# A change to a kernel

A Trainium2 kernel in Tile for eight cores. Each change is traced through the code before it is run; then its result is given, and at the end why.

## The inputs

From the reference program:

~~~python
D_MODEL = 1024
BATCH = 1
SEQ = 256
DEPTH = 2
N_MIXERS = 2
N_GDN_LAYERS = (DEPTH + 1) // 2
N_SB_LAYERS = DEPTH // 2
GDN_HEAD_DIM = 128
GDN_QK_HEADS = D_MODEL // 128
GDN_V_HEADS = 2 * GDN_QK_HEADS
GDN_KEY_DIM = GDN_QK_HEADS * GDN_HEAD_DIM
GDN_VAL_DIM = GDN_V_HEADS * GDN_HEAD_DIM
GDN_CONV_K = 4
GDN_CONV_DIM = 2 * GDN_KEY_DIM + GDN_VAL_DIM
GDN_IN_DIM = GDN_CONV_DIM + GDN_VAL_DIM + 2 * GDN_V_HEADS
GDN_CHUNK = 64
SB_HEAD_DIM = 128
SB_HEADS = D_MODEL // SB_HEAD_DIM
SB_DIM = SB_HEADS * SB_HEAD_DIM
SB_BLOCK = 128
FF_DIM = 7 * D_MODEL // 2
N_EXPERTS = 8
TOP_K = 2
DEEPNORM_ALPHA = (2.0 * DEPTH) ** 0.25
DEEPNORM_BETA = (8.0 * DEPTH) ** -0.25
LN_EPS = 1e-5
RMS_EPS = 1e-6
kernel_name = 'hybrid_gdn_stickbreak_moe_deepnorm'
~~~

The reference program's inputs, by name, type and shape, before any split over the cores:

~~~text
x: bfloat16 [1, 256, 1024]
gdn_w_in: bfloat16 [1, 1024, 6176]
gdn_conv_w: bfloat16 [1, 4, 4096]
gdn_a_log: bfloat16 [1, 16]
gdn_dt_bias: bfloat16 [1, 16]
gdn_norm_w: bfloat16 [1, 128]
gdn_w_out: bfloat16 [1, 2048, 1024]
sb_w_in: bfloat16 [1, 1024, 3072]
sb_w_out: bfloat16 [1, 1024, 1024]
ffn_w_gate: bfloat16 [1, 1024, 3584]
ffn_w_up: bfloat16 [1, 1024, 3584]
ffn_w_down: bfloat16 [1, 3584, 1024]
moe_router: bfloat16 [1, 1024, 8]
moe_w_gate: bfloat16 [1, 8, 1024, 3584]
moe_w_up: bfloat16 [1, 8, 1024, 3584]
moe_w_down: bfloat16 [1, 8, 3584, 1024]
ln_g: bfloat16 [2, 2, 1024]
ln_b: bfloat16 [2, 2, 1024]
~~~

## The kernel

This version passes the check below.

~~~python
from contextlib import ExitStack
import ml_dtypes
import numpy as np
import concourse.bass as bass
import concourse.tile as tile
from concourse import mybir
ALL = ("core_a", "core_b", "hbm")
GROUPS = [list(range(8))]
BF = mybir.dt.bfloat16
F32 = mybir.dt.float32
I32 = mybir.dt.int32
ACT = mybir.ActivationFunctionType
OP = mybir.AluOpType
ALPHA = 4.0 ** 0.25
LN_EPS = 1e-5
RMS_EPS = 1e-6
CAP = 96
CAP2 = 80
FC = 112
SLOT = 24576
LNEXP, SILU = "natural_log_exp_and_others", "silu_and_others"
def input_shard_spec():
    return {
        "ffn_w_gate": (None, None, ALL),
        "ffn_w_up": (None, None, ALL),
        "ffn_w_down": (None, ALL, None),
        "gdn_w_out": (None, ALL, None),
        "sb_w_out": (None, ALL, None),
        "moe_w_gate": (None, ALL, None, None),
        "moe_w_up": (None, ALL, None, None),
        "moe_w_down": (None, ALL, None, None),
    }
def _constants():
    i = np.arange(128)
    r, c = i[:, None], i[None, :]
    cols = [
        (r == c),
        np.ones((128, 128)),
        (r <= c),
        np.ones((128, 128)),
        (r < c),
        -1.0 * (r >= c),
        -1e30 * (r >= c),
    ]
    for m in (1, 2, 4, 8, 16, 32, 64):
        cols.append(-(((c // m) % 2 == 1) & (r // m == c // m - 1)).astype(np.float64))
    return np.concatenate([np.asarray(x, np.float64) for x in cols], axis=1).astype(ml_dtypes.bfloat16)
def kernel(tc: tile.TileContext, ins: dict, outs: list) -> None:
    nc = tc.nc
    out = outs[0]
    V, S, G, T = nc.vector, nc.scalar, nc.gpsimd, nc.tensor
    pid_sp = nc.sync.partition_id()
    pid_act = nc.scalar.partition_id()
    pid_g = nc.gpsimd.partition_id()
    pid_v = nc.vector.partition_id()
    const_dram = nc.inline_tensor(_constants(), name="kconst")
    with ExitStack() as st, ExitStack() as ph:
        cp = st.enter_context(tc.sbuf_pool(name="cp", bufs=1))
        wp = st.enter_context(tc.sbuf_pool(name="wp", bufs=1))
        cm = st.enter_context(tc.sbuf_pool(name="cm", bufs=1))
        ap_ = ph.enter_context(tc.sbuf_pool(name="ph_g", bufs=1))
        def phase(name):
            ph.close()
            return ph.enter_context(tc.sbuf_pool(name=f"ph_{name}", bufs=1, reuse_waits="tile"))
        ps = st.enter_context(tc.psum_pool(name="ps", bufs=8))
        def bank(shape, dt=F32, name="bk"):
            return ps.tile(shape, dt, name=name, tag="bk")
        def wtile(slot, off, shape, name):
            return wp.tile(shape, BF, name=name, offset=slot * SLOT + off)
        def table(name):
            tc.keep_in_program_order(S.preload_act_table_set(name))
        consts = cp.tile([128, 14 * 128], BF, name="consts")
        nc.sync.dma_start(out=consts[:, 0:512], in_=const_dram[:, 0:512])
        ident, ones, uincl, _, ustrict, nlincl, negm = (consts[:, 128 * n:128 * n + 128] for n in range(7))
        xr = wtile(3, 0, [128, 2, 1024], "xr")
        for t in range(2):
            nc.sync.dma_start(out=xr[:, t], in_=ins["x"][0, t * 128:(t + 1) * 128, :])
        w_in = ins["gdn_w_in"][0].rearrange("(k p) f -> p k f", p=128)
        wk = wtile(4, 0, [128, 8, 128], "wk")
        wq = wtile(4, 2048, [128, 8, 128], "wq")
        wv = wtile(4, 4096, [128, 8, 256], "wv")
        wz = wtile(4, 8192, [128, 8, 256], "wz")
        wo = wtile(4, 12288, [128, 2, 1024], "wo")
        wab = cp.tile([128, 8, 4], BF, name="wab")
        rows = cp.tile([1, 4], BF, name="rows")
        cwa = cp.tile([8, 128], BF, name="cwa")
        cwb = cp.tile([9, 128], BF, name="cwb")
        cwd = ins["gdn_conv_w"][0]
        nc.sync.dma_start(out=wk[:], in_=w_in[:, :, bass.ds(pid_sp * 128 + 1024, 128)])
        S.dma_start(out=cwa[0:4], in_=cwd[:, bass.ds(pid_act * 128 + 1024, 128)])
        S.dma_start(out=rows[:, 0:2], in_=ins["gdn_a_log"][:, bass.ds(pid_act * 2, 2)])
        S.dma_start(out=rows[:, 2:4], in_=ins["gdn_dt_bias"][:, bass.ds(pid_act * 2, 2)])
        S.dma_start(out=cwa[4:8], in_=cwd[:, bass.ds(pid_act * 128, 128)])
        G.dma_start(out=cwb[0:4], in_=cwd[:, bass.ds(pid_g * 256 + 2048, 128)])
        G.dma_start(out=cwb[4:8], in_=cwd[:, bass.ds(pid_g * 256 + 2176, 128)])
        G.dma_start(out=cwb[8:9], in_=ins["gdn_norm_w"][:, :])
        nc.sync.dma_start(out=wab[:, :, 0:2], in_=w_in[:, :, bass.ds(pid_sp * 2 + 6144, 2)])
        nc.sync.dma_start(out=wab[:, :, 2:4], in_=w_in[:, :, bass.ds(pid_sp * 2 + 6160, 2)])
        nc.sync.dma_start(out=wq[:], in_=w_in[:, :, bass.ds(pid_sp * 128, 128)])
        nc.sync.dma_start(out=wv[:], in_=w_in[:, :, bass.ds(pid_sp * 256 + 2048, 256)])
        nc.sync.dma_start(out=consts[:, 512:], in_=const_dram[:, 512:])
        nc.sync.dma_start(out=wz[:], in_=w_in[:, :, bass.ds(pid_sp * 256 + 4096, 256)])
        lnr = cp.tile([64, 128], BF, name="lnr")
        nc.sync.dma_start(out=lnr[0:32], in_=ins["ln_g"].rearrange("i j (c p) -> (i j c) p", p=128))
        nc.sync.dma_start(out=lnr[32:64], in_=ins["ln_b"].rearrange("i j (c p) -> (i j c) p", p=128))
        nc.sync.dma_start(out=wo[:], in_=ins["gdn_w_out"][0].rearrange("(k p) d -> p k d", p=128))
        fg = wtile(5, 0, [128, 8, 448], "fg")
        fu = wtile(5, 7168, [128, 8, 448], "fu")
        fd = wtile(5, 14336, [FC, 4, 1024], "fd")
        nc.sync.dma_start(out=fg[:], in_=ins["ffn_w_gate"][0].rearrange("(k p) f -> p k f", p=128))
        nc.sync.dma_start(out=fu[:], in_=ins["ffn_w_up"][0].rearrange("(k p) f -> p k f", p=128))
        nc.sync.dma_start(out=fd[:], in_=ins["ffn_w_down"][0].rearrange("(m p) d -> p m d", p=FC))
        sw = ins["sb_w_in"][0].rearrange("(k p) f -> p k f", p=128)
        swq = wtile(4, 16384, [128, 8, 128], "swq")
        swk = wtile(4, 18432, [128, 8, 128], "swk")
        swv = wtile(4, 20480, [128, 8, 128], "swv")
        swo = wtile(4, 22528, [128, 1024], "swo")
        rt = cp.tile([128, 8, 8], BF, name="rt")
        def load_sb():
            nc.sync.dma_start(out=swk[:], in_=sw[:, :, bass.ds(pid_sp * 128 + 1024, 128)])
            nc.sync.dma_start(out=swq[:], in_=sw[:, :, bass.ds(pid_sp * 128, 128)])
            nc.sync.dma_start(out=swv[:], in_=sw[:, :, bass.ds(pid_sp * 128 + 2048, 128)])
            nc.sync.dma_start(out=swo[:], in_=ins["sb_w_out"][0])
            nc.sync.dma_start(out=rt[:], in_=ins["moe_router"][0].rearrange("(k p) e -> p k e", p=128))
        mwg = ins["moe_w_gate"][0, 0].rearrange("(k p) f -> p k f", p=128)
        mwu = ins["moe_w_up"][0, 0].rearrange("(k p) f -> p k f", p=128)
        mwd = ins["moe_w_down"][0, 0].rearrange("(m p) d -> p m d", p=128)
        order = [0, 1, 2, 3, 5, 4, 6]
        mw = {}
        def load_moe(i, gate=None, slot=None, tag=""):
            s = order[i] % 6 if slot is None else slot
            g = wtile(s, 0, [128, 8, 512], f"mg{tag}{i}")
            u = wtile(s, 8192, [128, 8, 512], f"mu{tag}{i}")
            d = wtile(s, 16384, [128, 4, 1024], f"md{tag}{i}")
            dm = [nc.sync.dma_start(out=g[:], in_=mwg[:, :, i * 512:(i + 1) * 512]),
                  nc.sync.dma_start(out=u[:], in_=mwu[:, :, i * 512:(i + 1) * 512]),
                  nc.sync.dma_start(out=d[:], in_=mwd[:, 4 * i:4 * i + 4])]
            if gate is not None:
                for x in dm:
                    tc.add_manual_dep(x.ins, gate.ins.name, mybir.DependencyInfo(
                        mybir.DependencyClass.Sync, mybir.DependencyReason.DATA), reason="pace")
            mw[i] = (g, u, d)
        epsr = cp.tile([128, 2], F32, name="epsr")
        V.memset(epsr[:, 0:1], RMS_EPS)
        V.memset(epsr[:, 1:2], LN_EPS)
        table(LNEXP)
        def rsqrt(dst, src, eps, scale=1.0):
            S.activation(dst, src, ACT.Ln, bias=epsr[:, eps:eps + 1], scale=scale)
            return S.activation(dst, dst, ACT.Exp, scale=-0.5)
        def silu(dst, src):
            return S.activation(dst, src, ACT.Silu)
        def warm(src, n):
            pw_ = bank([128, 512], F32, "warm")
            for _ in range(n):
                T.matmul(pw_[:, 0:src.shape[1]], src[:, 0:128], src, start=True, stop=True)
            return pw_
        wz0 = wtile(3, 21504, [128, 512], "wz0")
        V.memset(wz0[:], 0.0)
        warm(wz0[:], 8)
        xT = wtile(3, 4096, [128, 8, 256], "xT")
        for t in range(2):
            pt = bank([128, 8, 128], BF, "pt")
            for k in range(8):
                T.transpose(pt[:, k], xr[:, t, k * 128:(k + 1) * 128], ident)
            V.tensor_copy(xT[:, 0:4, t * 128:(t + 1) * 128], pt[:, 0:4])
            S.copy(xT[:, 4:8, t * 128:(t + 1) * 128], pt[:, 4:8])
        pad = ap_.tile([128, 4, 259], BF, name="pad")
        G.memset(pad[:, :, 0:3], 0.0)
        cv = ap_.tile([128, 2, 256], F32, name="cv")
        se = ap_.tile([128, 2, 256], F32, name="se")
        vT = ap_.tile([128, 2, 256], BF, name="vT")
        convs = ((wk, 0), (wq, 0), (wv, 0), (wv, 128))
        cwt = cp.tile([128, 17], F32, name="cwt")
        diag = wtile(3, 17408, [128, 16, 128], "diag")
        def proj(n):
            w, o = convs[n]
            pp = bank([128, 256], F32, "pp")
            for k in range(8):
                T.matmul(pp[:], w[:, k, o:o + 128], xT[:, k], start=(k == 0), stop=(k == 7))
            S.copy(pad[:, n, 3:259], pp[:])
        def conv(n):
            pc = bank([128, 256], F32, "pc")
            for j in range(4):
                T.matmul(pc[:], diag[:, 4 * n + j], pad[:, n, j:j + 256], start=(j == 0), stop=(j == 3))
            return pc
        def silu_le(dst, src, tmp):
            S.activation(tmp, src, ACT.Exp, scale=-1.0)
            V.tensor_scalar(tmp, tmp, 1e18, None, OP.min)
            S.activation(tmp, tmp, ACT.Ln, bias=1.0)
            S.activation(tmp, tmp, ACT.Exp, scale=-1.0)
            V.tensor_tensor(dst, tmp, src, OP.mult)
        sq = ap_.tile([128, 2, 256], BF, name="sq")
        kq = ap_.tile([128, 2, 256], BF, name="kq")
        rn = ap_.tile([128, 2, 256], F32, name="rn")
        def l2norm(n):
            V.tensor_tensor(sq[:, n], cv[:, n], cv[:, n], OP.mult)
            pss = bank([128, 256], F32, "pss")
            T.matmul(pss[:], ones, sq[:, n], start=True, stop=True)
            rsqrt(rn[:, n], pss[:], 0)
            V.scalar_tensor_tensor(kq[:, n], cv[:, n], 1.0 if n == 0 else 128.0 ** -0.5, rn[:, n], OP.mult, OP.mult)
        def diags_of(eng, lo, hi):
            for n in range(lo, hi):
                eng.tensor_scalar(diag[:, n], ident, cwt[:, n:n + 1], None, OP.mult)
        vz = ap_.tile([128, 4, 256], F32, name="vz")
        zs = ap_.tile([128, 2, 256], F32, name="zs")
        def late_evac(n, src):
            V.tensor_scalar(vz[:, n], src, -43.0, None, OP.max)
        def late_silu(n, eng):
            dst = vT[:, n] if n < 2 else zs[:, n - 2]
            tmp = se[:, n % 2]
            S.activation(tmp, vz[:, n], ACT.Exp, scale=-1.0)
            S.activation(tmp, tmp, ACT.Ln, bias=1.0)
            S.activation(tmp, tmp, ACT.Exp, scale=-1.0)
            if n < 2:
                eng.tensor_tensor(dst, tmp, vz[:, n], OP.mult)
            else:
                V.scalar_tensor_tensor(dst, vz[:, n], cwt[:, 16:17], tmp, OP.mult, OP.mult)
        def z_proj(h):
            pp = bank([128, 256], F32, "pz")
            for k in range(8):
                T.matmul(pp[:], wz[:, k, h * 128:(h + 1) * 128], xT[:, k], start=(k == 0), stop=(k == 7))
            late_evac(2 + h, pp[:])
        proj(0)
        p1 = bank([128, 8], BF, "p1")
        T.transpose(p1[:], cwa[:], ident[0:8, 0:8])
        V.tensor_copy(cwt[:, 0:8], p1[:])
        diags_of(V, 0, 4)
        silu_le(cv[:, 0], conv(0)[:], se[:, 0])
        p3 = bank([128, 4], F32, "p3")
        T.matmul(p3[:], ones[0:1, :], rows[:], start=True, stop=True)
        hp = cp.tile([128, 4], F32, name="hp")
        V.tensor_copy(hp[:], p3[:])
        pab = bank([128, 2, 4], F32, "pab")
        for t in range(2):
            for k in range(8):
                T.matmul(pab[:, t], xT[:, k, t * 128:(t + 1) * 128], wab[:, k], start=(k == 0), stop=(k == 7))
        u = ap_.tile([128, 2, 4], F32, name="u")
        V.tensor_scalar(u[:, :, 0:2], pab[:, :, 0:2], -1.0, None, OP.mult)
        V.tensor_tensor(u[:, :, 2:4], pab[:, :, 2:4], hp[:, 2:4].unsqueeze(1).to_broadcast([128, 2, 2]), OP.add)
        nu = ap_.tile([128, 2, 4], F32, name="nu")
        V.scalar_tensor_tensor(nu[:], u[:], -1.0, u[:], OP.mult, OP.min)
        ea = cp.tile([128, 2], F32, name="ea")
        S.activation(ea[:], hp[:, 0:2], ACT.Exp)
        eu = ap_.tile([128, 2, 4], F32, name="eu")
        S.activation(eu[:], nu[:], ACT.Exp)
        lu = ap_.tile([128, 2, 4], F32, name="lu")
        S.activation(lu[:], eu[:], ACT.Ln, bias=1.0)
        sp = ap_.tile([128, 2, 4], F32, name="sp")
        V.scalar_tensor_tensor(sp[:], u[:], 0.0, lu[:], OP.max, OP.add)
        lnb = ap_.tile([128, 2, 2], F32, name="lnb")
        V.tensor_scalar(lnb[:], sp[:, :, 0:2], -1.0, None, OP.mult)
        g = ap_.tile([128, 2, 2], F32, name="g")
        V.scalar_tensor_tensor(g[:], sp[:, :, 2:4], -1.0, ea[:].unsqueeze(1).to_broadcast([128, 2, 2]), OP.mult, OP.mult)
        proj(1)
        diags_of(V, 4, 8)
        p1 = bank([128, 10], BF, "p1b")
        T.transpose(p1[:, 0:9], cwb[:], ident[0:9, 0:9])
        V.tensor_copy(cwt[:, 8:17], p1[:, 0:9])
        diags_of(G, 8, 16)
        l2norm(0)
        pq = conv(1)
        silu_le(cv[:, 1], pq[:], se[:, 1])
        g2 = ap_.tile([128, 2, 2, 2], BF, name="g2")
        V.tensor_copy(g2[:, 0], g[:])
        V.tensor_tensor(g2[:, 1], g[:], g2[:, 0], OP.subtract)
        g2f = ap_.tile([128, 2, 2, 2], F32, name="g2f")
        V.tensor_copy(g2f[:], g2[:])
        pgc = bank([128, 2, 2], F32, "pgc")
        for n in range(2):
            T.matmul(pgc[:, 0], uincl, g2[:, n, 0], start=(n == 0), stop=(n == 1))
        for n in range(2):
            T.matmul(pgc[:, 1], uincl, g2[:, n, 1], start=(n == 0), stop=False)
            T.matmul(pgc[:, 1], ones, g2[:, n, 0], start=False, stop=(n == 1))
        gc = ap_.tile([128, 2, 2], F32, name="gc")
        V.tensor_copy(gc[:], pgc[:])
        gb = wp.tile([128, 2, 2, 2, 128], BF, name="gb", offset=3 * SLOT + 15360)
        pgr = bank([128, 2, 256], F32, "pgr")
        urow = consts[:, 256:512]
        for h in range(2):
            for t in range(2):
                for n in range(2):
                    if h == 0:
                        V.tensor_scalar(gb[:, n, t, h], ones, g2f[:, n, t, h:h + 1], None, OP.mult)
                    else:
                        S.mul(gb[:, n, t, h], ones, g2f[:, n, t, h:h + 1])
            for n in range(2):
                T.matmul(pgr[:, h], gb[:, n, 0, h], urow, start=(n == 0), stop=False)
            for n in range(2):
                T.matmul(pgr[:, h, 128:256], gb[:, n, 1, h], uincl, start=False, stop=(n == 1))
        dt_ = ap_.tile([128, 2, 384], F32, name="dt")
        lgc = ap_.tile([128, 2], F32, name="lgc")
        V.tensor_tensor(lgc[:], lnb[:, 0], gc[:, 0], OP.subtract)
        for h in range(2):
            for t, c in ((0, 0), (1, 256)):
                V.tensor_scalar(dt_[:, h, c:c + 128], pgr[:, h, t * 128:t * 128 + 128], gc[:, t, h:h + 1], 0.0, OP.subtract, OP.min)
            S.activation(dt_[:, h, 128:256], pgr[:, h, 128:256], ACT.Exp, bias=lgc[:, h:h + 1])
            for t, c in ((0, 0), (1, 256)):
                S.activation(dt_[:, h, c:c + 128], dt_[:, h, c:c + 128], ACT.Exp, bias=lnb[:, t, h:h + 1])
        lt = ap_.tile([128, 2, 384], BF, name="lt")
        at = ap_.tile([128, 2, 384], BF, name="at")
        lm = [wtile(3, 8192 + 1024 * n, [128, 2, 2, 128], f"lm{n}") for n in range(7)]
        mk = [consts[:, 896 + 128 * n:1024 + 128 * n].unsqueeze(1).to_broadcast([128, 2, 128]) for n in range(7)]
        chains = [(h, t) for h in range(2) for t in range(2)]
        xx = {}
        def diags(a, h):
            return a[:, h].rearrange("p (b c) -> p b c", c=128)[:, 0:3:2]
        def start_chain(h):
            V.tensor_tensor(lm[0][:, h], diags(lt, h), mk[0], OP.mult)
            for t in range(2):
                x0 = ap_.tile([128, 2, 128], BF, name=f"xx{h}{t}", bufs=2)
                V.tensor_tensor(x0[:, 1], lm[0][:, h, t], ident, OP.add)
                px = bank([128, 128], BF, "px0")
                T.transpose(px[:], x0[:, 1], ident)
                S.copy(x0[:, 0], px[:])
                xx[h, t] = x0
        def scores(n, dst):
            pkk = bank([128, 384], F32, "pkk")
            T.matmul(pkk[:, 0:256], kq[:, 0, 0:128], kq[:, n], start=True, stop=True)
            T.matmul(pkk[:, 256:384], kq[:, 0, 128:256], kq[:, n, 128:256], start=True, stop=True)
            for h in range(2):
                V.tensor_tensor(dst[:, h], pkk[:], dt_[:, h], OP.mult)
                if n == 0:
                    start_chain(h)
        proj(2)
        scores(0, lt)
        for n in range(1, 7):
            for h in range(2):
                (V if n < 3 else G).tensor_tensor(lm[n][:, h], diags(lt, h), mk[n], OP.mult)
        hown = cm.tile([128, 8, 32], F32, name="hown", bufs=2)
        lnt = cp.tile([128, 2, 4, 8], F32, name="lnt")
        p2 = bank([128, 64], BF, "p2")
        for lev in range(1, 7):
            for h, t in chains:
                x0 = xx[h, t]
                x1 = ap_.tile([128, 2, 128], BF, name=f"xx{h}{t}", bufs=2)
                pz = bank([128, 128], F32, "pzz")
                px = bank([128, 2, 128], F32, "px")
                Z = ap_.tile([128, 128], BF, name=f"Z{h}{t}", bufs=2)
                T.matmul(pz[:], lm[lev][:, h, t], x0[:, 0], start=True, stop=True)
                V.tensor_copy(Z[:], pz[:])
                if lev < 6:
                    T.matmul(px[:, 0], ident, x0[:, 0], start=True, stop=False)
                    T.matmul(px[:, 0], x0[:, 1], Z[:], start=False, stop=True)
                    S.copy(x1[:, 0], px[:, 0])
                T.matmul(px[:, 1], ident, x0[:, 1], start=True, stop=False)
                T.matmul(px[:, 1], Z[:], x0[:, 1], start=False, stop=True)
                if h + t < 2:
                    V.tensor_copy(x1[:, 1], px[:, 1])
                else:
                    S.copy(x1[:, 1], px[:, 1])
                xx[h, t] = x1
            if lev == 1:
                proj(3)
            if lev == 2:
                late_evac(0, conv(2)[:])
                l2norm(1)
            if lev == 3:
                late_evac(1, conv(3)[:])
                scores(1, at)
                late_silu(0, V)
            if lev == 5:
                z_proj(1)
                late_silu(2, V)
            if lev == 6:
                late_silu(3, V)
            if lev == 4:
                late_silu(1, V)
                z_proj(0)
                for h in range(2):
                    G.tensor_tensor(diags(at, h), diags(at, h), uincl.unsqueeze(1).to_broadcast([128, 2, 128]), OP.mult)
                V.tensor_copy(hown[:], xT[:, :, bass.ds(pid_v * 32, 32)])
                T.transpose(p2[:], lnr[:], ident[0:64, 0:64])
                V.tensor_copy(lnt[:].rearrange("p a b c -> p (a b c)"), p2[:])
        vr = ap_.tile([128, 2, 2, 128], BF, name="vr")
        pv = bank([128, 2, 2, 128], BF, "pv")
        for t in range(2):
            for h in range(2):
                T.transpose(pv[:, t, h], vT[:, h, t * 128:(t + 1) * 128], ident)
        V.tensor_copy(vr[:], pv[:])
        w_ = ap_.tile([128, 2, 2, 128], BF, name="w_")
        r1 = ap_.tile([128, 2, 128], BF, name="r1")
        osq = ap_.tile([128, 2, 256], BF, name="osq")
        orn = ap_.tile([128, 2, 256], F32, name="orn")
        og = ap_.tile([128, 2, 256], BF, name="og")
        def cp_(h, dst, src):
            (V.tensor_copy if h == 0 else S.copy)(dst, src)
        pw = [bank([128, 3, 128], F32, "pw") for h in range(2)]
        po = [bank([128, 256], F32, "po") for h in range(2)]
        for h in range(2):
            T.matmul(pw[h][:, 0], xx[h, 0][:, 1], vr[:, 0, h], start=True, stop=True)
            cp_(h, w_[:, 0, h], pw[h][:, 0])
        for h in range(2):
            T.matmul(pw[h][:, 1], lt[:, h, 128:256], w_[:, 0, h], start=True, stop=True)
            V.tensor_tensor(r1[:, h], vr[:, 1, h], pw[h][:, 1], OP.subtract)
        for h in range(2):
            T.matmul(pw[h][:, 2], xx[h, 1][:, 1], r1[:, h], start=True, stop=True)
            cp_(h, w_[:, 1, h], pw[h][:, 2])
        for h in range(2):
            T.matmul(po[h][:], w_[:, 0, h], at[:, h, 0:256], start=True, stop=False)
            T.matmul(po[h][:, 128:256], w_[:, 1, h], at[:, h, 256:384], start=False, stop=True)
            S.activation(osq[:, h], po[h][:], ACT.Square)
            V.tensor_tensor(zs[:, h], po[h][:], zs[:, h], OP.mult)
        for h in range(2):
            pos_ = bank([128, 256], F32, "pos_")
            T.matmul(pos_[:], ones, osq[:, h], start=True, stop=True)
            rsqrt(orn[:, h], pos_[:], 0, scale=1.0 / 128)
            V.tensor_tensor(og[:, h], zs[:, h], orn[:, h], OP.mult)
        def evac(i, dst, src):
            if i % 2 == 0:
                V.tensor_copy(dst, src)
            else:
                S.copy(dst, src)
        def out_half(half, lhs, rhs, nk, add=None):
            ysend = add or cm.tile([128, 8, 4, 32], BF, name="ys", bufs=2)
            for j in range(2):
                py = bank([128, 2, 256], F32, "py")
                for mm in range(2):
                    for k in range(nk):
                        T.matmul(py[:, mm], lhs(k, 4 * half + 2 * j + mm), rhs(k), start=(k == 0), stop=(k == nk - 1))
                dst = ysend[:, :, 2 * j:2 * j + 2, :].rearrange("p r m t -> p m r t")
                src = py[:].rearrange("p m (r t) -> p m r t", r=8)
                if add:
                    for mm in range(2):
                        V.tensor_tensor(dst[:, mm], dst[:, mm], src[:, mm], OP.add)
                else:
                    evac(j, dst, src)
            return ysend
        def send_half(name, half, ysend):
            rec = cm.tile([128, 8, 128], BF, name="rec", bufs=2)
            with tc.collective(replica_groups=GROUPS, shared_outs=[rec[:]], sems=1, stream=f"rs_{name}{half}") as cc:
                (s,) = cc.sems
                inc = cc.remote_dma_broadcast_einops(
                    rec[:], ysend[:].rearrange("p r m t -> p r (m t)"), remote_sem=s, rearrange="R P S F -> S P R F")
                cc.wait_inc(s, inc, acquire=[rec[:]])
            return rec
        def out_proj(name, lhs, rhs, nk):
            halves = []
            for half in range(2):
                ysend = out_half(half, lhs, rhs, nk)
                halves.append(send_half(name, half, ysend))
            warm(ysend[:].rearrange("p a b c -> p (a b c)")[:, 0:256], 3)
            return halves
        def reduce_ln(name, idx, recs, hown):
            y = cm.tile([128, 8, 32], F32, name="lny")
            yb = cm.tile([128, 8, 2, 32], BF, name="lnyb")
            pst = bank([128, 2, 32], F32, "pst")
            hf = [slice(0, 4), slice(4, 8)]
            psums = [bank([128, 4, 32], F32, "prs") for _ in range(2)]
            for half in range(2):
                for s_ in range(8):
                    T.matmul(psums[half][:].rearrange("p a b -> p (a b)"), ident, recs[half][:, s_], start=(s_ == 0), stop=(s_ == 7))
            for half in range(2):
                yh = y[:, hf[half]]
                V.scalar_tensor_tensor(yh, hown[:, hf[half]], ALPHA, psums[half][:], OP.mult, OP.add)
                S.copy(yb[:, hf[half], 0], yh)
                V.tensor_tensor(yb[:, hf[half], 1], yh, yh, OP.mult)
                for k in range(4 * half, 4 * half + 4):
                    T.matmul(pst[:], ones, yb[:, k], start=(k == 0), stop=(k == 7))
            st_ = cm.tile([128, 3, 32], F32, name="lnst")
            V.tensor_scalar(st_[:, 0], pst[:, 0], 1.0 / 1024, None, OP.mult)
            V.scalar_tensor_tensor(st_[:, 1], pst[:, 0], -1.0 / 1024, st_[:, 0], OP.mult, OP.mult)
            var = V.scalar_tensor_tensor(st_[:, 2], pst[:, 1], 1.0 / 1024, st_[:, 1], OP.mult, OP.add)
            rsqrt(st_[:, 2], st_[:, 2], 1)
            if idx < 3:
                warm(yb[:].rearrange("p a b c -> p (a b c)")[:, 256:512], 7)
                pw_ = bank([128, 96], F32, "warm")
                stf = st_[:].rearrange("p a b -> p (a b)")
                for _ in range(4):
                    T.matmul(pw_[0:96, :], stf, stf, start=True, stop=True)
            hs = []
            bb = lnt[:, 1, idx].unsqueeze(2).to_broadcast([128, 8, 32])
            with tc.issue_after(var.ins):
                for half in range(2):
                    yh = y[:, hf[half]]
                    V.tensor_tensor(yh, yh, st_[:, 0].unsqueeze(1).to_broadcast([128, 4, 32]), OP.subtract)
                    V.tensor_tensor(yh, yh, lnt[:, 0, idx, hf[half]].unsqueeze(2).to_broadcast([128, 4, 32]), OP.mult)
                for half in range(2):
                    yh = y[:, hf[half]]
                    V.tensor_tensor(yh, yh, st_[:, 2].unsqueeze(1).to_broadcast([128, 4, 32]), OP.mult)
                    o = cm.tile([128, 4, 32], BF, name=f"hs{half}")
                    dst = o[:] if idx < 3 else o[:].rearrange("p (j c) t -> p c j t", j=2)
                    src = [a if idx < 3 else a.rearrange("p (c j) t -> p c j t", j=2) for a in (yh, bb[:, hf[half]])]
                    V.tensor_tensor(dst, src[0], src[1], OP.add)
                    hs.append(o)
            hn = None
            if idx < 3:
                hn = cm.tile([128, 8, 32], F32, name="hown", bufs=2)
                G.tensor_tensor(hn[:], y[:], bb, OP.add)
            return hs, hn
        def gather(name, hs):
            res = []
            for half in range(2):
                hT = cm.tile([128, 8, 4, 32], BF, name=f"hT{half}", bufs=2)
                with tc.collective(replica_groups=GROUPS, shared_outs=[hT[:]], sems=1, stream=f"ag_{name}{half}") as cc:
                    (s,) = cc.sems
                    inc = cc.remote_dma_broadcast_einops(
                        hT[:].rearrange("p r k t -> p r (k t)"), hs[half][:].rearrange("p k t -> p (k t)"),
                        remote_sem=s, repeat="R P F -> S P R F")
                    cc.wait_inc(s, inc, acquire=[hT[:]])
                res.append(hT)
            warm(hs[1][:].rearrange("p a b -> p (a b)"), 14)
            return lambda k: res[k // 4][:, :, k % 4]
        load_sb()
        load_moe(0)
        load_moe(1)
        ys = out_proj("g", lambda k, m: wo[:, k, m * 128:(m + 1) * 128], lambda k: og[:, k], 2)
        hs, hn = reduce_ln("g", 0, ys, hown)
        table(SILU)
        hT = gather("g", hs)
        ap_ = phase("f")
        hid = ap_.tile([FC, 4, 256], BF, name="hid")
        sg = ap_.tile([FC, 4, 256], F32, name="sg")
        first = None
        for j in range(2):
            pg = bank([FC, 2, 256], F32, "pg")
            pu = bank([FC, 2, 256], F32, "pu")
            for w, p in ((fg, pg), (fu, pu)):
                for mm in range(2):
                    m = 2 * j + mm
                    for k in range(8):
                        i = T.matmul(p[:, mm], w[:, k, m * FC:(m + 1) * FC], hT(k), start=(k == 0), stop=(k == 7))
                        first = first or i
            silu(sg[:, 2 * j:2 * j + 2], pg[:])
            V.tensor_tensor(hid[:, 2 * j:2 * j + 2], sg[:, 2 * j:2 * j + 2], pu[:], OP.mult)
        table(LNEXP)
        load_moe(2, first)
        ys = out_proj("f", lambda k, m: fd[:, k, m * 128:(m + 1) * 128], lambda k: hid[:, k], 4)
        hs, hn = reduce_ln("f", 1, ys, hn)
        hT = gather("f", hs)
        ap_ = phase("s")
        slf = cp.tile([128, 2, 128], F32, name="slf")
        G.tensor_copy(slf[:, 0], nlincl)
        G.tensor_scalar(slf[:, 1], ones, -1.0, None, OP.mult)
        qk = ap_.tile([128, 2, 256], BF, name="sqk")
        first = None
        for n, w in enumerate((swk, swq)):
            pp = bank([128, 256], F32, "pq")
            for k in range(8):
                i = T.matmul(pp[:], w[:, k], hT(k), start=(k == 0), stop=(k == 7))
                first = first or i
            if n == 0:
                V.tensor_scalar(qk[:, 0], pp[:], 128.0 ** -0.5, None, OP.mult)
            else:
                S.copy(qk[:, 1], pp[:])
        load_moe(3, first)
        def logits(pa, pb, last):
            for t in range(2):
                T.matmul(pa[:, t], qk[:, 0, t * 128:t * 128 + 128], qk[:, 1, 128:256], start=True, stop=last and t == 0)
                if t == 1:
                    T.matmul(pa[:, 1], ident, negm, start=False, stop=last)
            T.matmul(pb[:], qk[:, 0, 0:128], qk[:, 1, 0:128], start=True, stop=False)
            T.matmul(pb[:], ident, negm, start=False, stop=last)
        za, zb = bank([128, 2, 128], F32, "za"), bank([128, 128], F32, "zb")
        logits(za, zb, True)
        na = ap_.tile([128, 2, 128], F32, name="na")
        nb = ap_.tile([128, 128], F32, name="nb")
        for n_, p in ((na, za), (nb, zb)):
            V.tensor_scalar(n_[:], p[:], 40.0, None, OP.min)
            S.activation(n_[:], n_[:], ACT.Exp)
            S.activation(n_[:], n_[:], ACT.Ln, bias=1.0)
            V.tensor_tensor(n_[:], p[:], n_[:], OP.max)
        la, lb = [bank([128, 128], F32, f"la{t}") for t in range(2)], bank([128, 128], F32, "lb")
        att = ap_.tile([128, 3, 128], BF, name="att")
        for t in range(2):
            T.matmul(la[t][:], qk[:, 0, t * 128:t * 128 + 128], qk[:, 1, 128:256], start=True, stop=False)
        T.matmul(la[1][:], ident, negm, start=False, stop=False)
        T.matmul(lb[:], qk[:, 0, 0:128], qk[:, 1, 0:128], start=True, stop=False)
        T.matmul(lb[:], ident, negm, start=False, stop=False)
        T.matmul(la[1][:], slf[:, 0], na[:, 1], start=False, stop=True)
        T.matmul(la[0][:], slf[:, 1], na[:, 1], start=False, stop=False)
        T.matmul(la[0][:], slf[:, 0], na[:, 0], start=False, stop=True)
        T.matmul(lb[:], slf[:, 0], nb[:], start=False, stop=True)
        S.activation(att[:, 2], la[1][:], ACT.Exp)
        S.activation(att[:, 1], la[0][:], ACT.Exp)
        S.activation(att[:, 0], lb[:], ACT.Exp)
        vt = ap_.tile([128, 256], BF, name="svt")
        pp = bank([128, 256], F32, "pvs")
        for k in range(8):
            T.matmul(pp[:], swv[:, k], hT(k), start=(k == 0), stop=(k == 7))
        V.tensor_copy(vt[:], pp[:])
        vs = ap_.tile([128, 2, 128], BF, name="vs")
        pp = bank([128, 2, 128], BF, "pvs2")
        for t in range(2):
            T.transpose(pp[:, t], vt[:, t * 128:(t + 1) * 128], ident)
        V.tensor_copy(vs[:], pp[:])
        poT = bank([128, 256], F32, "poT")
        T.matmul(poT[:, 128:256], vs[:, 0], att[:, 1], start=True, stop=False)
        T.matmul(poT[:, 128:256], vs[:, 1], att[:, 2], start=False, stop=True)
        T.matmul(poT[:, 0:128], vs[:, 0], att[:, 0], start=True, stop=True)
        oT = ap_.tile([128, 256], BF, name="oT")
        V.tensor_copy(oT[:], poT[:])
        ys = out_proj("s", lambda k, m: swo[:, m * 128:(m + 1) * 128], lambda k: oT[:], 1)
        hs, hn = reduce_ln("s", 2, ys, hn)
        hT = gather("s", hs)
        ap_ = phase("m")
        iota_f = cp.tile([128, max(CAP, CAP2)], F32, name="iota_f")
        G.iota(iota_f[:], pattern=[[1, max(CAP, CAP2)]], base=0, channel_multiplier=0, allow_small_or_imprecise_dtypes=True)
        iota8 = cp.tile([128, 8], F32, name="iota8")
        G.iota(iota8[:], pattern=[[1, 8]], base=0, channel_multiplier=0, allow_small_or_imprecise_dtypes=True)
        pidf = cp.tile([128, 1], F32, name="pidf")
        V.tensor_copy(pidf[:], iota8[:, bass.ds(pid_v, 1)])
        hc = ap_.tile([128, 8, 256], BF, name="hc")
        for k in range(8):
            evac(k, hc[:, k].rearrange("p (r t) -> p r t", r=8), hT(k))
        plg = bank([128, 2, 8], F32, "plg")
        for t in range(2):
            for k in range(8):
                first = T.matmul(plg[:, t], hc[:, k, t * 128:(t + 1) * 128], rt[:, k], start=(k == 0), stop=(k == 7))
        load_moe(4, first)
        load_moe(5, first)
        lg = ap_.tile([128, 2, 8], F32, name="lg")
        V.tensor_copy(lg[:], plg[:])
        hrow = ap_.tile([128, 2, 1024], BF, name="hrow")
        for t in range(2):
            pt = bank([128, 8, 128], BF, "pt2")
            for k in range(8):
                T.transpose(pt[:, k], hc[:, k, t * 128:(t + 1) * 128], ident)
            for j in range(2):
                S.copy(hrow[:, t, 512 * j:512 * j + 512], pt[:, 4 * j:4 * j + 4])
        m8 = ap_.tile([128, 2, 8], F32, name="m8")
        ix = ap_.tile([128, 2, 8], mybir.dt.uint32, name="ix")
        ixf = ap_.tile([128, 2, 2], F32, name="ixf")
        oh = ap_.tile([128, 2, 2], F32, name="oh")
        msk = ap_.tile([128, 2], BF, name="msk")
        for t in range(2):
            V.max(m8[:, t], lg[:, t])
            V.max_index(ix[:, t], m8[:, t], lg[:, t])
        V.tensor_copy(ixf[:], ix[:, :, 0:2])
        V.tensor_scalar(oh[:], ixf[:], pidf[:], None, OP.is_equal)
        V.tensor_tensor(msk[:], oh[:, :, 0], oh[:, :, 1], OP.add)
        ppos = bank([128, 3], F32, "ppos")
        T.matmul(ppos[:, 0:1], ustrict, msk[:, 0:1], start=True, stop=True)
        T.matmul(ppos[:, 1:2], ustrict, msk[:, 1:2], start=True, stop=False)
        T.matmul(ppos[:, 1:2], ones, msk[:, 0:1], start=False, stop=True)
        T.matmul(ppos[:, 2:3], ones, msk[:, 0:1], start=True, stop=False)
        T.matmul(ppos[:, 2:3], ones, msk[:, 1:2], start=False, stop=True)
        posf = ap_.tile([128, 2], F32, name="posf")
        V.scalar_tensor_tensor(posf[:], ppos[:, 0:2], 1.0, msk[:], OP.add, OP.mult)
        V.tensor_scalar(posf[:], posf[:], -1.0, None, OP.add)
        cnt = ap_.tile([1, 1], I32, name="cnt")
        V.tensor_copy(cnt[:], ppos[0:1, 2:3])
        gt = ap_.tile([128, 2, 3], F32, name="gt")
        gate = ap_.tile([128, 2], BF, name="gate")
        V.tensor_tensor(gt[:, :, 2], m8[:, :, 1], m8[:, :, 0], OP.subtract)
        S.activation(gt[:, :, 1], gt[:, :, 2], ACT.Exp)
        table(SILU)
        V.tensor_scalar(gt[:, :, 0], gt[:, :, 1], 1.0, None, OP.add)
        V.reciprocal(gt[:, :, 0], gt[:, :, 0])
        V.tensor_tensor(gt[:, :, 1], gt[:, :, 1], gt[:, :, 0], OP.mult)
        V.tensor_tensor(gt[:, :, 0:2], gt[:, :, 0:2], oh[:], OP.mult)
        V.tensor_tensor(gate[:], gt[:, :, 0], gt[:, :, 1], OP.add)
        def dispatch(base, n, tag):
            P = ap_.tile([128, 2, n], BF, name=f"P{tag}")
            for t in range(2):
                V.tensor_scalar(P[:, t], iota_f[:, 0:n], float(base), posf[:, t:t + 1], OP.add, OP.is_equal)
            xg = ap_.tile([128, 8, n], BF, name=f"xg{tag}")
            for half in range(2):
                pxg = bank([128, 4, n], F32, "pxg")
                for k in range(4):
                    kk = 4 * half + k
                    for t in range(2):
                        T.matmul(pxg[:, k], hrow[:, t, kk * 128:(kk + 1) * 128], P[:, t], start=(t == 0), stop=(t == 1))
                evac(half, xg[:, 4 * half:4 * half + 4], pxg[:])
            pgs = bank([n, 1], F32, "pgs")
            for t in range(2):
                T.matmul(pgs[:], P[:, t], gate[:, t:t + 1], start=(t == 0), stop=(t == 1))
            gs = ap_.tile([n, 1], F32, name=f"gs{tag}")
            V.tensor_copy(gs[:], pgs[:])
            pS = bank([n, 2, 128], BF, "pS")
            for t in range(2):
                T.transpose(pS[:, t], P[:, t], ident)
            Sm = ap_.tile([n, 256], BF, name=f"Sm{tag}")
            V.tensor_copy(Sm[:], pS[:].rearrange("p t c -> p (t c)"))
            return xg, gs, Sm
        def slice_hidden(i, xg, n):
            wg, wu, _ = mw[i]
            pg = bank([128, 4, n], F32, "mpg")
            pu = bank([128, 4, n], F32, "mpu")
            for w, p in ((wg, pg), (wu, pu)):
                for m in range(4):
                    for k in range(8):
                        T.matmul(p[:, m], w[:, k, m * 128:(m + 1) * 128], xg[:, k], start=(k == 0), stop=(k == 7))
            sg = ap_.tile([128, 4, n], F32, name="msg", tag=f"msg{n}", bufs=2)
            hd = ap_.tile([128, 4, n], BF, name="mhd", tag=f"mhd{n}", bufs=2)
            silu(sg[:], pg[:])
            V.tensor_tensor(hd[:], sg[:], pu[:], OP.mult)
            return hd
        def slice_down(i, hd, pd, first, last):
            wd = mw[i][2]
            for k in range(4):
                for m in range(8):
                    T.matmul(pd[m // 4][:, m % 4], wd[:, k, m * 128:(m + 1) * 128], hd[:, k],
                             start=(first and k == 0 and m % 4 == 0), stop=(last and k == 3), skip_group_check=True)
        def slots_out(pd, gs, n, tag):
            yt = ap_.tile([128, 8, n], BF, name=f"yt{tag}")
            ysl = ap_.tile([n, 1024], BF, name=f"ysl{tag}")
            for j in range(2):
                evac(j, yt[:, 4 * j:4 * j + 4], pd[j][:])
            for j in range(2):
                pyt = bank([n, 4, 128], BF, "pyt")
                for m in range(4):
                    T.transpose(pyt[:, m], yt[:, 4 * j + m], ident)
                src = pyt[:].rearrange("p a b -> p (a b)")
                if j == 0:
                    V.tensor_scalar(ysl[:, 0:512], src, gs[:], None, OP.mult)
                else:
                    S.mul(ysl[:, 512:1024], src, gs[:])
            return ysl
        count = nc.values_load(cnt[:], min_val=0, max_val=256)
        xg, gs, Sm = dispatch(0, CAP, "")
        pd = [bank([128, 4, CAP], F32, f"mpd{j}") for j in range(2)]
        prev = None
        for n, i in enumerate(range(7)):
            hd = slice_hidden(i, xg, CAP)
            if prev is not None:
                slice_down(prev[0], prev[1], pd, n == 1, False)
            if n == 0:
                load_moe(6)
            prev = (i, hd)
        table(LNEXP)
        slice_down(prev[0], prev[1], pd, False, True)
        ysl = slots_out(pd, gs, CAP, "")
        ysm = [out_half(half, lambda e, m: ysl[:, m * 128:(m + 1) * 128], lambda e: Sm[:], 1) for half in range(2)]
        with tc.If(count > CAP):
            rest = [dispatch(base, CAP2, f"o{n}") for n, base in enumerate(range(CAP, 256, CAP2))]
            og_ = wtile(1, 0, [128, 8, 512], "og_")
            ou_ = wtile(1, 8192, [128, 8, 512], "ou_")
            od_ = wtile(1, 16384, [128, 4, 1024], "od_")
            ya = [wp.tile([CAP2, 1024], F32, name=f"ya{n}", offset=2 * SLOT + 4096 * n) for n in range(len(rest))]
            for t in ya:
                V.memset(t[:], 0.0)
            with tc.For_i(0, 7, 1) as it:
                nc.sync.dma_start(out=og_[:], in_=mwg[:, :, bass.ds(it * 512, 512)])
                nc.sync.dma_start(out=ou_[:], in_=mwu[:, :, bass.ds(it * 512, 512)])
                nc.sync.dma_start(out=od_[:], in_=mwd[:, bass.ds(it * 4, 4)])
                for n, (xg2, _, _) in enumerate(rest):
                    pg, pu = (bank([CAP2, 512], F32, "opg") for _ in range(2))
                    for w, p in ((og_, pg), (ou_, pu)):
                        for k in range(8):
                            T.matmul(p[:], xg2[:, k], w[:, k], start=(k == 0), stop=(k == 7))
                    sg = wp.tile([CAP2, 512], F32, name="osg", offset=2 * SLOT + 8192)
                    hr = wp.tile([CAP2, 512], BF, name="ohr", offset=2 * SLOT + 10240)
                    hd = wp.tile([128, 4, CAP2], BF, name="ohd", offset=2 * SLOT + 11264)
                    silu(sg[:], pg[:])
                    V.tensor_tensor(hr[:], sg[:], pu[:], OP.mult)
                    pt = bank([128, 4, CAP2], BF, "opt")
                    for k in range(4):
                        T.transpose(pt[:, k], hr[:, k * 128:(k + 1) * 128], ident[0:CAP2, 0:CAP2])
                    V.tensor_copy(hd[:], pt[:])
                    for j in range(2):
                        pd2 = bank([CAP2, 512], F32, "opd")
                        for k in range(4):
                            T.matmul(pd2[:], hd[:, k], od_[:, k, j * 512:(j + 1) * 512], start=(k == 0), stop=(k == 3))
                        yj = ya[n][:, j * 512:(j + 1) * 512]
                        V.tensor_tensor(yj, yj, pd2[:], OP.add)
            for n, (_, gs2, Sm2) in enumerate(rest):
                yo = wp.tile([CAP2, 1024], BF, name="yo", offset=2 * SLOT + 12288)
                V.tensor_scalar(yo[:], ya[n][:], gs2[:], None, OP.mult)
                for half in range(2):
                    out_half(half, lambda e, m: yo[:, m * 128:(m + 1) * 128], lambda e: Sm2[:], 1, add=ysm[half])
        ys = [send_half("m", half, ysm[half]) for half in range(2)]
        pw_ = warm(ysm[1][:].rearrange("p a b c -> p (a b c)")[:, 0:256], 3)
        S.copy(epsr[0:1, 0:1], pw_[0:1, 0:1])
        table(LNEXP)
        hs, hn = reduce_ln("m", 3, ys, hn)
        rows_ = out[0].rearrange("(r t) (c p) -> c t r p", r=8, c=4)
        orow = [ap_.tile([64, 256], BF, name=f"orow{half}") for half in range(2)]
        for half in range(2):
            pf = bank([64, 2, 128], BF, "pf")
            for j in range(2):
                T.transpose(pf[:, j], hs[half][:, 2 * j:2 * j + 2].rearrange("p c t -> p (c t)"), ident)
            evac(half, orow[half][:], pf[:].rearrange("p a b -> p (a b)"))
        fin = [ap_.tile([64, 8, 256], BF, name=f"fin{half}") for half in range(2)]
        for half in range(2):
            with tc.collective(replica_groups=GROUPS, shared_outs=[fin[half][:]], sems=1, stream=f"fin{half}") as cc:
                (s,) = cc.sems
                inc = cc.remote_dma_broadcast_einops(fin[half][:], orow[half][:], remote_sem=s, repeat="R P F -> S P R F")
                cc.wait_inc(s, inc, acquire=[fin[half][:]])
        for half in range(2):
            for c in range(2):
                (nc.sync if c == 0 else nc.scalar).dma_start(out=rows_[2 * half + c], in_=fin[half][32 * c:32 * c + 32])
~~~

## The check

Each version is built for the chip and then run in the instruction-level simulator with its race detector on. The run must end, and the outputs must be finite and agree with the reference within bounds. A version can fail by a data race, a semaphore race, a deadlock, NaN or inf, wrong values, a read of memory that it has not written, or a refusal by the build. The simulator fills memory that was never written with NaN and refuses most reads of bytes that still belong to an earlier tile. Tile gives a tile its slot at its first write; tiles of one tag take their slots in the order in which the code first writes them, while other ready work may be reordered; a deadlock over slots is found when the kernel is built.

## Change 1, to the kernel above

~~~diff
--- before.py
+++ after.py
@@ -14,8 +14,8 @@
 ALPHA = 4.0 ** 0.25
 LN_EPS = 1e-5
 RMS_EPS = 1e-6
-CAP = 96
-CAP2 = 80
+CAP = 128
+CAP2 = 128
 FC = 112
 SLOT = 24576
 LNEXP, SILU = "natural_log_exp_and_others", "silu_and_others"
@@ -637,8 +637,9 @@
         posf = ap_.tile([128, 2], F32, name="posf")
         V.scalar_tensor_tensor(posf[:], ppos[:, 0:2], 1.0, msk[:], OP.add, OP.mult)
         V.tensor_scalar(posf[:], posf[:], -1.0, None, OP.add)
-        cnt = ap_.tile([1, 1], I32, name="cnt")
-        V.tensor_copy(cnt[:], ppos[0:1, 2:3])
+        cnt = ap_.tile([1, 2], I32, name="cnt")
+        V.tensor_scalar(cnt[:, 1:2], ppos[0:1, 2:3], 1.0, float(CAP), OP.max, OP.min)
+        V.tensor_copy(cnt[:, 0:1], ppos[0:1, 2:3])
         gt = ap_.tile([128, 2, 3], F32, name="gt")
         gate = ap_.tile([128, 2], BF, name="gate")
         V.tensor_tensor(gt[:, :, 2], m8[:, :, 1], m8[:, :, 0], OP.subtract)
@@ -679,7 +680,7 @@
             for w, p in ((wg, pg), (wu, pu)):
                 for m in range(4):
                     for k in range(8):
-                        T.matmul(p[:, m], w[:, k, m * 128:(m + 1) * 128], xg[:, k], start=(k == 0), stop=(k == 7))
+                        T.matmul(live(p[:, m]), w[:, k, m * 128:(m + 1) * 128], live(xg[:, k]), start=(k == 0), stop=(k == 7))
             sg = ap_.tile([128, 4, n], F32, name="msg", tag=f"msg{n}", bufs=2)
             hd = ap_.tile([128, 4, n], BF, name="mhd", tag=f"mhd{n}", bufs=2)
             silu(sg[:], pg[:])
@@ -689,13 +690,13 @@
             wd = mw[i][2]
             for k in range(4):
                 for m in range(8):
-                    T.matmul(pd[m // 4][:, m % 4], wd[:, k, m * 128:(m + 1) * 128], hd[:, k],
+                    T.matmul(live(pd[m // 4][:, m % 4]), wd[:, k, m * 128:(m + 1) * 128], live(hd[:, k]),
                              start=(first and k == 0 and m % 4 == 0), stop=(last and k == 3), skip_group_check=True)
         def slots_out(pd, gs, n, tag):
-            yt = ap_.tile([128, 8, n], BF, name=f"yt{tag}")
             ysl = ap_.tile([n, 1024], BF, name=f"ysl{tag}")
             for j in range(2):
-                evac(j, yt[:, 4 * j:4 * j + 4], pd[j][:])
+                o, i = (a.shape_from_register((shape_v, shape_s)[j]) for a in (yt[:, 4 * j:4 * j + 4], pd[j][:]))
+                V.tensor_copy(o, i) if j == 0 else S.activation(o, i, ACT.Copy)
             for j in range(2):
                 pyt = bank([n, 4, 128], BF, "pyt")
                 for m in range(4):
@@ -706,19 +707,29 @@
                 else:
                     S.mul(ysl[:, 512:1024], src, gs[:])
             return ysl
-        count = nc.values_load(cnt[:], min_val=0, max_val=256)
+        count = nc.values_load(cnt[:, 0:1], min_val=0, max_val=256)
+        used = nc.values_load(cnt[:, 1:2], min_val=1, max_val=CAP)
+        shape_t, shape_v, shape_s = T.shape_register(0), V.shape_register(0), S.shape_register(0)
+        yt = ap_.tile([128, 8, CAP], BF, name="yt")
+        G.memset(yt[:], 0.0)
+        def live(a):
+            return a.shape_from_register(shape_t)
+        tc.keep_in_program_order(V.move_shape([shape_v], [[(1, used), (CAP, 4)]]))
+        tc.keep_in_program_order(S.move_shape([shape_s], [[(1, used), (CAP, 4)]]))
         xg, gs, Sm = dispatch(0, CAP, "")
         pd = [bank([128, 4, CAP], F32, f"mpd{j}") for j in range(2)]
-        prev = None
-        for n, i in enumerate(range(7)):
-            hd = slice_hidden(i, xg, CAP)
-            if prev is not None:
-                slice_down(prev[0], prev[1], pd, n == 1, False)
-            if n == 0:
-                load_moe(6)
-            prev = (i, hd)
-        table(LNEXP)
-        slice_down(prev[0], prev[1], pd, False, True)
+        streamed = tc.keep_in_program_order(T.move_shape([shape_t], [[(1, used)]]))
+        with tc.issue_after(streamed.ins):
+            prev = None
+            for n, i in enumerate(range(7)):
+                hd = slice_hidden(i, xg, CAP)
+                if prev is not None:
+                    slice_down(prev[0], prev[1], pd, n == 1, False)
+                if n == 0:
+                    load_moe(6)
+                prev = (i, hd)
+            table(LNEXP)
+            slice_down(prev[0], prev[1], pd, False, True)
         ysl = slots_out(pd, gs, CAP, "")
         ysm = [out_half(half, lambda e, m: ysl[:, m * 128:(m + 1) * 128], lambda e: Sm[:], 1) for half in range(2)]
         with tc.If(count > CAP):
~~~

### Trace

1. The diff, hunk by hunk.
 - `CAP`, `CAP2` go from 96 and 80 to 128 and 128. This alters `iota_f`, `P`, `xg`, `gs`, `Sm`, `msg`, `mhd`, `mpg`, `mpu`, `mpd` and the overflow tiles.
 - `cnt` becomes [1, 2]; column 1 gets the count clamped to 1..128, column 0 the raw count.
 - `slice_hidden`: the matmul output and moving operand pass through `live(...)`.
 - `slice_down`: the same for `pd` and `hd`.
 - `slots_out`: the local `yt` goes; the evacuation from `pd` uses `shape_v` / `shape_s`.
 - Driver: `used`, three shape registers, a zeroed `yt`, three `move_shape` calls, and the loop placed under `tc.issue_after(streamed.ins)`.

2. Do the larger PSUM tiles still fit a bank? `mpg`, `mpu`, `mpd` and `pxg` are [128, 4, 128] F32, 4·128·4 = 2048 bytes, exactly one bank. `pS` is 512 bytes, `pyt` 1024, `opg` and `opd` 2048, `opt` 1024. Every one is within a bank.

3. Overflow tiles. `range(128, 256, 128)` gives one base, so `rest` has one entry and covers positions 128..255. With the first 128 this covers all 256 tokens. In slot 2, `ya0` holds 0..4096, `osg` 8192..10240, `ohr` 10240..11264, `ohd` 4·128·2 = 1024 bytes at 11264..12288, and `yo` begins at 12288. No overlap. `ident[0:128, 0:128]` is the whole identity. SBUF growth is small: `msg` goes from 1536 to 2048 bytes in two buffers, `mhd` from 768 to 1024, and one overflow dispatch set disappears.

4. `cnt`. `V.tensor_scalar(cnt[:, 1:2], ppos[0:1, 2:3], 1.0, float(CAP), OP.max, OP.min)` has one PSUM input and an SBUF output, legal for VectorE. Column 0 is written by the copy, column 1 by this op, before both `values_load` calls. With 256 tokens and two choices among eight experts the mean is 64 tokens per core; `used` lies in 1..128.

5. Are the shape registers set before use? `streamed` is moved ahead of the loop and `issue_after` ties every TensorE instruction traced there to it. `shape_v` and `shape_s` are moved under `keep_in_program_order`, before `dispatch`, while their readers are in `slots_out`, after all seven slices. `live` is defined in the same function scope before the first call of `slice_hidden`, so the closure resolves. The [(1, used), (CAP, 4)] shape matches `yt[:, 4j:4j+4]` and `pd[j][:]`, whose block step is 128 elements.

6. The accumulation bits of `pd`. For i = 0, k = 0, the `start` flag is set at m = 0 and m = 4, one per bank. The Trainium skill's PSUM page states that such a first matmul clears the written bits of the whole bank, and a later matmul without the flag overwrites where the bit is clear. So m = 1, 2, 3 overwrite their own `used` columns, and later k and slices add to the same columns. With `used` constant the live columns hold proper sums.

7. Who reads the columns of `pd` past `used`? Only `slots_out`, whose evacuations have the register shape. Columns past `used` in `yt` come from `G.memset(yt[:], 0.0)`, an SBUF write GpSimd may do. The transposes of `yt[:, 4 * j + m]` therefore read defined bytes in all 128 columns, and `gs` is zero for those slots. This suspicion closes.

8. Who reads the columns of `mpg` and `mpu` past `used`? Trip i = 0, with `used` = 64 as an example. `pg = bank([128, 4, n], F32, "mpg")` with n = 128. For each m the eight matmuls write `live(p[:, m])`, that is columns 0..63 of block m, floats 128m..128m+63 of the bank. Floats 128m+64..128m+127 get no write from this tile. The next unchanged lines are `silu(sg[:], pg[:])` and `V.tensor_tensor(hd[:], sg[:], pu[:], OP.mult)`.

9. Is that read narrowed somewhere? `silu` is `S.activation(dst, src, ACT.Silu)`, with no shape register; `pg[:]` spans 4·128 floats. The multiply takes `pu[:]` whole as well. Neither line is in the diff, and no memset of `pg` or `pu` stands between `bank(...)` and the read. So ScalarE reads 4·64 floats per partition that this tile never wrote.

10. What do those bytes hold? The tag "bk" has eight slots, and dozens of banks were used before the expert slices, so the slot's earlier owner is another tile, such as a dispatch or router bank. The `start=True` clears bits only; the same PSUM page says bytes not written keep old data. The contents are therefore another tile's leftovers, which the check refuses to have read, even though the result is later discarded.

11. Would the result matter numerically? The garbage goes to `sg` and to `hd` columns past `used`; `slice_down` reads `live(hd[:, k])`, columns 0..`used`−1 only. So the output would not change through it; the failure is in the read itself.

12. A middle trip (i = 3) and the last (i = 6) repeat this with fresh banks of the rotation: `pg` and `pu` get new owners, each written in `used` of 128 columns per block and read whole. Only a core with at least 128 tokens (`used` = 128) would write every column, and all eight cores at once cannot: the selections total 512, a mean of 64.

13. Remaining places. `dispatch` writes `pxg` in full, so `xg` is fully defined. The overflow loop uses no shape register and writes its banks whole.

14. Weighing. Sizes, bit handling, register order and `yt` hold up. The full-width `silu(sg[:], pg[:])` after narrowed matmuls reads unwritten PSUM on every schedule, on the first expert slice of any core with fewer than 128 tokens. The forecast is a refused read of stale or never-written bytes, met before any output exists.

Verdict before the run: it reads memory that it has not written, or goes out of bounds (chance of passing: 21 in 100).

### Result

The version read memory that it had not written, or went out of bounds.

~~~text
concourse.bass_interp.WorkerFailure: Worker process crashed during simulation: 1 (exit code 1), 2 (exit code 1), 3 (exit code 1), 4 (exit code 1), 5 (exit code 1), 6 (exit code 1), 7 (exit code 1), 8 (exit code 1)
Worker 1 raised RuntimeError: Attempt to read data for psum tensor mpg_1613 (id: 141) accessed memory that's potentially conflicting with
- py_1312 (line 67, id: 122)
(The other workers' errors are in this exception's `raised`, and on stderr.)
~~~

## Trying a fix

Steps 8 to 10 found it. `mpg_1613` is the bank that `silu(sg[:], pg[:])` reads whole, and `py_1312`, from `out_half`, owned its unwritten bytes earlier. `pu` has the same gap. Both need defined columns past `used`; a zero before the narrowed matmuls supplies them.

~~~diff
--- before.py
+++ after.py
@@ -678,4 +678,6 @@
             pg = bank([128, 4, n], F32, "mpg")
             pu = bank([128, 4, n], F32, "mpu")
+            for p in (pg, pu):
+                V.memset(p[:], 0.0)
             for w, p in ((wg, pg), (wu, pu)):
                 for m in range(4):
~~~

Each bank is now written whole before its matmuls, which overwrite the live columns through `start`, so the whole reads meet sums or zeros. `sg` and `hd` stay full. The first write moves to VectorE in the same tag order: `pd` takes two of eight slots and three slices take six. Left as risk are the register shapes in `slots_out`, which the crash hid. Chance of passing: 79 in 100.

The patched version passed the check.

The run confirms that defined bytes in both banks are enough, and that the register shapes in `slots_out` pass; the patched version was not run on a chip. The patch removes the read of unwritten bytes and keeps the narrowed matmuls. It adds 14 memsets on VectorE, two in each of seven slices, and each slice's matmuls wait for theirs. It only quiets the check: the zeros reach only columns past `used` of `sg` and `hd`, which no later matmul streams, so the output is the same without them. The try's sentence that both banks need defined columns past `used` holds only while the reads stay whole. The code shows another place to mend: the activation and the multiply could be narrowed by `shape_s` and `shape_v`, as `slots_out` does. That was not run.

## Why change 1 failed

The rule that decides the case is the check's refusal to read bytes that still belong to an earlier tile, and the message shows it. Before the change the matmuls wrote all `n` columns of each of the four blocks, so the whole reads by `silu` and the multiply met only written bytes.

On a chip (not run) the stale columns would only reach columns of `hd` past `used`, which `live(hd[:, k])` never streams; the columns are independent, so the result would not change. The Trainium skill's PSUM page says that bytes of a zero region which the matmul does not write keep their old data and stay readable. Only the checker objects.

The trace in hindsight. The forecast was right, by the real cause: steps 8 to 10 decided it, and step 11 adds that the values would not matter.

Step 7 holds: `P` has no matching token in the slots past `used`, so `gs` is zero there, and the zeroed `yt` closes that read.

Step 10 offered "such as a dispatch or router bank" as the earlier owner. That was a guess; the message names an output-projection bank from `out_half`.

Step 12's "all eight cores at once cannot" is right, as 512 selections over eight cores average 64. The message shows all eight workers crashing, though it prints only worker 1's error.

The first result settles that an activation's whole read after a narrowed write is refused when the bytes left unwritten still belong to an earlier tile. The patched version keeps the register order of step 5 and the narrowed evacuations of step 7, and its pass settles them in the simulator for this input.

To carry over. When a change narrows a matmul's output to a run-time width, follow every later reader of that PSUM tile and check that each is narrowed too or that the rest is written first.
